# A change to a kernel

A Trainium2 kernel in raw Bass. Each change is traced through the code before it is run; then its result is given, and at the end why.

## The inputs

From the reference program:

~~~python
D_MODEL = 2048
BATCH = 1
SEQ = 512
DEPTH = 1
CHUNK = 64
WINDOW = 128
WINDOW_CHUNKS = WINDOW // CHUNK
ROPE_THETA = 10000.0
EPS = 1e-6
Q_BLOCK = 128
MASK_VALUE = -1e30
A_HEADS = 16
A_KV_HEADS = 2
A_HEAD_DIM = 64
A_WIDTH = A_HEADS * A_HEAD_DIM
B_HEADS = 8
B_Q_LORA = 512
B_KV_LORA = 256
B_NOPE = 128
B_ROPE = 64
B_V = 128
B_WIDTH = B_HEADS * B_V
MIX_WIDTH = A_WIDTH + B_WIDTH
A_Q_COLS = A_WIDTH
A_K_COLS = A_KV_HEADS * A_HEAD_DIM
A_V_COLS = A_KV_HEADS * A_HEAD_DIM
A_G_COLS = A_WIDTH
B_CQ_COLS = B_Q_LORA
B_CKV_COLS = B_KV_LORA
B_KR_COLS = B_ROPE
B_G_COLS = B_WIDTH
IN_COLS = A_Q_COLS + A_K_COLS + A_V_COLS + A_G_COLS + B_CQ_COLS + B_CKV_COLS + B_KR_COLS + B_G_COLS
kernel_name = "hybrid_swa_sink_mla_gated_block"
_drawn_inputs = setup_inputs
def setup_inputs(seed: int = 0) -> dict:
    key = jax.random.key(seed)
    ks = jax.random.split(key, 10)
    f32 = jnp.float32
    x = jax.random.normal(ks[0], (BATCH, SEQ, D_MODEL), f32)
    norm_in_w = 1.0 + 0.02 * jax.random.normal(ks[1], (D_MODEL,), f32)
    w_in = jax.random.normal(ks[2], (D_MODEL, IN_COLS), f32) * D_MODEL ** -0.5
    sinks_a = jax.random.normal(ks[3], (A_HEADS,), f32)
    q_a_norm_w = 1.0 + 0.02 * jax.random.normal(ks[4], (B_Q_LORA,), f32)
    w_q_b = jax.random.normal(ks[5], (B_Q_LORA, B_HEADS * (B_NOPE + B_ROPE)), f32) * B_Q_LORA ** -0.5
    kv_a_norm_w = 1.0 + 0.02 * jax.random.normal(ks[6], (B_KV_LORA,), f32)
    w_kv_b = jax.random.normal(ks[7], (B_KV_LORA, B_HEADS * (B_NOPE + B_V)), f32) * B_KV_LORA ** -0.5
    w_out = jax.random.normal(ks[8], (MIX_WIDTH, D_MODEL), f32) * MIX_WIDTH ** -0.5
    final_norm_w = 1.0 + 0.02 * jax.random.normal(ks[9], (D_MODEL,), f32)
    return {"x": x, "norm_in_w": norm_in_w, "w_in": w_in, "sinks_a": sinks_a,
            "q_a_norm_w": q_a_norm_w, "w_q_b": w_q_b, "kv_a_norm_w": kv_a_norm_w,
            "w_kv_b": w_kv_b, "w_out": w_out, "final_norm_w": final_norm_w}
def setup_inputs(seed=0):
    import zlib
    import numpy as np
    out = dict(_drawn_inputs(seed))
    spreads = {}
    factors = {'norm_in_w': 8.0,
     'sinks_a': 8.0,
     'q_a_norm_w': 8.0,
     'kv_a_norm_w': 8.0,
     'final_norm_w': 2.786}
    for name, (base, spread) in spreads.items():
        noise = np.random.default_rng([zlib.crc32(name.encode()), seed]).standard_normal(out[name].shape)
        drawn = base * np.exp(spread * noise) if base else spread * noise
        out[name] = __import__('jax').numpy.asarray(drawn.astype(out[name].dtype))
    for name, factor in factors.items():
        out[name] = (out[name] * factor).astype(out[name].dtype)
    return out
~~~

## The kernel

This version passes the check below. Parts that the changes do not touch are left out, as marked.

~~~python
from contextlib import ExitStack
import concourse.bass as bass
import numpy as np
from concourse import mybir
ALU = mybir.AluOpType
ACT = mybir.ActivationFunctionType
AX = mybir.AxisListType
F32 = mybir.dt.float32
F32R = mybir.dt.float32r
BF16 = mybir.dt.bfloat16
P = 128
D_MODEL, SEQ = 2048, 512
# ... lines 13 to 19 left out
B_SCALE = (B_NOPE + B_ROPE) ** -0.5
K_IN = D_MODEL // P
TOK = SEQ // P
# ... lines 23 to 26 left out
CE = 1024
# ... lines 28 to 38 left out
VISITS, PART = 16, 512
TILES_DONE = (1, 0, 3, 2)
# ... lines 41 to 71 left out
def build(nc, w_stream, w_pairs, x_t, x_nat, gains, final_w, tables, out):
    with ExitStack() as ctx:
        def sem(name):
            return ctx.enter_context(nc.semaphore(name))
# ... lines 76 to 96 left out
        r_raw, r_hi, r_lo = region(RAW * CE * 4), region(HL * CE * 4), region(HL * CE * 4)
        w_raw = at("w_raw", [P, RAW, CE], F32, r_raw)
        w_hi = at("w_hi", [P, HL, CE], F32R, r_hi)
        w_lo = at("w_lo", [P, HL, CE], F32R, r_lo)
        t_at = [r_x + 56 * KB, r_raw, r_lo + 8 * KB, r_lo]
        t_raw = [at(f"t_raw{n}", [P, 4, PART], F32, o) for n, o in enumerate(t_at)]
# ... lines 103 to 120 left out
        fin = at("fin", [P, TOK, 3], F32, region(64))
# ... lines 122 to 144 left out
        xs = at("xs", [P, 2, CE], F32, r4)
        sq = at("sq", [P, 2, CE], F32, r4 + 8 * KB)
        sq_hi = at("sq_hi", [P, SEQ], F32R, r4 + 10 * KB)
        sq_lo = at("sq_lo", [P, SEQ], F32R, r4 + 12 * KB)
        acc = at("acc", [P, CE], F32, r4 + 16 * KB)
# ... lines 150 to 189 left out
        def part_slots(v, g):
            return slice(2, 4) if g == 1 else slice(1, 2) if v < 8 else slice(0, 2)
# ... lines 192 to 199 left out
        w_landed = [sem(f"w_landed{i}") for i in range(RAW)]
        w_hi_ready, w_lo_ready, w_used = sem("w_hi_ready"), sem("w_lo_ready"), sem("w_used")
        x_landed = [sem(f"x_landed{i}") for i in range(XS)]
        second_landed, w_first, k0_low = sem("second_landed"), sem("w_first"), sem("k0_low")
        x_first, x_hi_ready, x_lo_ready, x_squared, x_summed = sem("x_first"), sem("x_hi_ready"), sem("x_lo_ready"), sem("x_squared"), sem("x_summed")
        gains_landed, tables_landed, rot_landed = sem("gains_landed"), sem("tables_landed"), sem("rot_landed")
        fold_landed, kr_folded = sem("fold_landed"), sem("kr_folded")
        y0_landed, y1_landed, y_landed, fw_landed, fws_landed = sem("y0_landed"), sem("y1_landed"), sem("y_landed"), sem("fw_landed"), sem("fws_landed")
        fw1_landed = sem("fw1_landed")
        t_landed = [sem(f"t_landed{n}") for n in range(4)]
        u_summed, u_high, u_low, p_summed, p_high, p_low = sem("u_summed"), sem("u_high"), sem("u_low"), sem("p_summed"), sem("p_high"), sem("p_low")
        t_summed, t_high, t_used, m_done, y_added = sem("t_summed"), sem("t_high"), sem("t_used"), sem("m_done"), sem("y_added")
        t_low = [sem("t_low0"), sem("t_low1")]
        consts_set = sem("consts_set")
        norm_hi, norm_sum, norm_total, norm_root, norm_recip = sem("norm_hi"), sem("norm_sum"), sem("norm_total"), sem("norm_root"), sem("norm_recip")
        proj_done, proj_evac, gate_evac = sem("proj_done"), sem("proj_evac"), sem("gate_evac")
        rotated, lat_scaled, lat_hi, lat_lo = sem("rotated"), sem("lat_scaled"), sem("lat_hi"), sem("lat_lo")
        v_turned, v_kept, squares = sem("v_turned"), sem("v_kept"), sem("squares")
        a_zeroed, a_q_hi, a_q_lo, a_kv_hi, a_kv_lo = sem("a_zeroed"), sem("a_q_hi"), sem("a_q_lo"), sem("a_kv_hi"), sem("a_kv_lo")
        a_scores, a_summed, a_max, a_shift, a_exp, a_recip, a_probs = sem("a_scores"), sem("a_summed"), sem("a_max"), sem("a_shift"), sem("a_exp"), sem("a_recip"), sem("a_probs")
        a_low = sem("a_low")
        a_turned, a_pt_hi, a_pt_lo, a_pv, a_out = sem("a_turned"), sem("a_pt_hi"), sem("a_pt_lo"), sem("a_pv"), sem("a_out")
        gate_silu, gated = sem("gate_silu"), sem("gated")
        cqs_split, b_hi, b_lo = sem("cqs_split"), sem("b_hi"), sem("b_lo")
        b_rot_evac, b_rot, b_rot_hi, b_rot_lo = sem("b_rot_evac"), sem("b_rot"), sem("b_rot_hi"), sem("b_rot_lo")
        b_low_kept = sem("b_low_kept")
        b_mask, b_scores, b_max, b_exp, b_recip, b_probs = sem("b_mask"), sem("b_scores"), sem("b_max"), sem("b_exp"), sem("b_recip"), sem("b_probs")
        b_turned, b_pt_hi, b_pt_lo, b_pv, b_out = sem("b_turned"), sem("b_pt_hi"), sem("b_pt_lo"), sem("b_pv"), sem("b_out")
        m_hi, m_lo, m_lo_pool = sem("m_hi"), sem("m_lo"), sem("m_lo_pool")
        o_done, o_evac, o_squared, o_gained, o_rest, o_root = sem("o_done"), sem("o_evac"), sem("o_squared"), sem("o_gained"), sem("o_rest"), sem("o_root")
        o_recip, stored = sem("o_recip"), sem("stored")
        left, right = ([sem(f"{side}{t}") for t in range(TOK)] for side in ("left", "right"))
        block = ctx.enter_context(nc.Block())
        @block.sync
        def _(sp):
            sp.dma_start(xs_at[0], w_stream[0, :, :]).then_inc(w_landed[0], 16)
            sp.dma_start(xs_at[1], x_t[0, :, :]).then_inc(second_landed, 16)
            for j in range(1, 8):
                if j == RAW:
                    sp.wait_ge(k0_low, 1)
                elif j > RAW:
                    sp.wait_ge(w_lo_ready, j - 1)
                sp.dma_start(w_raw[:, j % RAW, :], w_stream[j, :, :]).then_inc(w_landed[j % RAW], 16)
                if j >= XS - 1:
                    sp.wait_ge(x_lo_ready, max(1, j - XS + 1))
                    sp.wait_ge(x_squared, max(1, j - XS + 1))
                sp.dma_start(xs_at[(j + 1) % XS], x_t[j, :, :]).then_inc(x_landed[(j + 1) % XS], 16)
            with sp.Fori(0, (CHUNKS - 8) // RAW) as i:
                for s in range(RAW):
                    sp.wait_ge(w_lo_ready, RAW * i + (7 + s))
                    sp.dma_start(w_raw[:, s, :], w_stream[bass.ds(RAW * i + (8 + s), 1), :, :].rearrange("a p c -> (a p) c"))\
                        .then_inc(w_landed[s], 16)
            sp.wait_ge(w_lo_ready, WO0 + 16)
            sp.dma_start(t_raw[1][:, :, :], w_pairs[1, :, :, :]).then_inc(t_landed[1], 16)
            sp.wait_ge(w_used, WO0 + 14)
            sp.dma_start(t_raw[2][:, :, :], w_pairs[2, :, :, :]).then_inc(t_landed[2], 16)
# ... lines 256 to 267 stand in the diff
                sp.dma_start(out[0, P * t:P * t + P, CE:], y[:, t, CE:]).then_inc(stored, 16)
# ... lines 269 to 275 stand in the diff
                pool.wait_ge(w_hi_ready, c + 1)
                pool.tensor_tensor(w_lo[:, s % HL, :], w_raw[:, s % RAW, :], w_hi[:, s % HL, :].bitcast(F32), ALU.subtract)\
                    .then_inc(w_lo_ready, 1)
            def b_tile_low(p, j):
                n, par = 6 * p + SPLIT[j], p % 2
                pool.wait_ge(b_hi, n + 1)
                src = b_tmp[:, n % 2, :]
                if j in (1, 2):
                    dst, hi = vb_lo[par][:, 2 * j - 2:2 * j, :], vb_hi[par][:, 2 * j - 2:2 * j, :]
                    src = src.rearrange("p (a b) -> p a b", a=2)
                else:
                    dst, hi = (kn_lo, kn_hi) if j in (0, 3) else (qn_lo, qn_hi)
                    dst, hi = dst[par][:, j in (3, 6), :], hi[par][:, j in (3, 6), :]
                pool.tensor_tensor(dst, src, hi.bitcast(F32), ALU.subtract).then_inc(b_lo, 1)
            def mixed_low(j):
                pool.wait_ge(m_hi, j + 1)
                if j == 6:
                    pool.wait_ge(b_lo, 6 * PAIRS)
                pool.tensor_tensor(mx_lo[j][:, :, :], mixed[:, 2 * j:2 * j + 2, :], mx_hi[j][:, :, :].bitcast(F32), ALU.subtract)\
                    .then_inc(m_lo_pool, 1)
            b_head = PB0 + AHEAD + 2
            pool.wait_ge(w_lo_ready, 8)
# ... lines 298 to 313 left out
            for ct in range(2):
                pool.wait_ge(gate_silu, 12 + ct + 1)
                pool.wait_ge(a_out, 12 + 5)
                pool.tensor_tensor(mixed[:, 6 + ct, :], mixed[:, 6 + ct, :], gate_tmp[:, ct, :], ALU.mult).then_inc(gated, 1)
# ... lines 318 to 328 left out
                    if p == PAIRS - 1 and f in M_AT:
                        mixed_low(M_AT[f])
                    for c in B_CHUNKS[p].get(f, ()):
                        low_part(PB0 + c, PB0 + c)
            def gained(t, n):
                cols = slice(SEQ * n, SEQ * n + SEQ)
                pool.tensor_tensor(y[:, t, cols], y[:, t, cols], fw[n][:, :], ALU.mult).then_inc(o_gained, 1)
            for c in range(WO0 + 4 + AHEAD, WO0 + 16):
                low_part(c, c)
                if c == WO0 + 12:
                    pool.wait_ge(fw_landed, 16)
                    for t in range(TOK):
                        pool.wait_ge(o_squared, t + 2)
                        gained(t, 0)
            pool.wait_ge(fw1_landed, 16)
            for t in range(TOK):
                pool.wait_ge(o_squared, 4 + t + 2)
                pool.wait_ge(t_low[1], 2 + t)
                gained(t, 1)
            pool.wait_ge(fws_landed, 32)
            pool.wait_ge(t_low[1], 16)
# ... lines 350 to 366 stand in the diff
                act.wait_ge(w_landed[s % RAW], 8 * (c - s % RAW) + 16)
                if not isinstance(c, int) or c >= HL:
                    act.wait_ge(w_used, c - (HL - 1))
                act.activation(w_hi[:, s % HL, :], w_raw[:, s % RAW, :], ACT.Copy).then_inc(w_hi_ready, 1)
            def x_high(j):
                q = (j + 1) % XS
                act.wait_ge(x_landed[q], 16 * ((j + 1) // XS + (q >= 2)))
                for h in range(2):
                    k = 2 * j + h
                    ins = act.activation(x_hi[:, k, :], xs_at[q][:, SEQ * h:SEQ * h + SEQ], ACT.Copy, scale=g_in[:, k:k + 1])
                ins.then_inc(x_hi_ready, 1)
            def x_square(j):
                if j == 0:
                    act.activation(sq_at[0].rearrange("p (a b) -> p a b", a=2), xs[:, :, SEQ:], ACT.Square).then_inc(x_squared, 1)
                else:
                    act.activation(sq_at[j], xs_at[(j + 1) % XS], ACT.Square).then_inc(x_squared, 1)
            act.dma_start(gain[:, :], gains[:, :]).then_inc(gains_landed, 16)
            def preload(func):
                act.activation(preloaded[:, :], eps[:, :], func)
            act.wait_ge(consts_set, 2)
            preload(ACT.Copy)
            act.wait_ge(w_landed[0], 16)
            for u in range(2):
                half = slice(SEQ // 2 * u, SEQ // 2 * u + SEQ // 2)
                act.activation(w_hi[:, 0, half], xs[:, 0, half], ACT.Copy).then_inc(w_first, 1)
            act.wait_ge(second_landed, 16)
            act.activation(w_hi[:, 0, SEQ:], xs[:, 1, 0:SEQ], ACT.Copy).then_inc(w_hi_ready, 1)
            act.wait_ge(gains_landed, 16)
            act.activation(x_hi[:, 1, :], xs[:, 1, SEQ:], ACT.Copy, scale=g_in[:, 1:2]).then_inc(x_hi_ready, 1)
# ... lines 396 to 403 left out
            def root(n, total, width):
                act.wait_ge(norm_total, n)
                act.wait_ge(consts_set, 2)
                act.activation(t2[:, :], total, ACT.Sqrt, bias=eps[:, :], scale=1.0 / width).then_inc(norm_root, 1)
            def a_split_k(t):
                act.wait_ge(a_scores, 4 * t)
                act.activation(k_parts[:, 0, CHUNK:], k_dup[:, t // 2, :], ACT.Copy).then_inc(a_kv_hi, 1)
            def a_split_v(t):
                act.wait_ge(a_pv, 4 * t + 1)
                g = t // 2
                act.activation(va[:, :, 0, :], v_f[:, :, 64 * g:64 * g + 64], ACT.Copy).then_inc(a_kv_hi, 1)
            def a_split_q(t):
                act.wait_ge(a_scores, 4 * t)
                for e in range(2):
                    h = slice(64 * e, 64 * e + 64)
                    act.activation(qs[h, :, :, e, :], mixed[h, 2 * t:2 * t + 2, :].rearrange("p m (c q) -> p m c q", q=CHUNK), ACT.Copy)\
                        .then_inc(a_q_hi, 1)
            for c in range(GT0):
# ... lines 422 to 441 left out
                if c == QA0 + 4:
# ... lines 443 to 446 left out
                    act.activation(ckv_hi[:, :, :], ckv[:, :, :], ACT.Copy).then_inc(lat_hi, 1)
            def a_exps(t, u):
# ... lines 449 to 451 left out
                for k in range(4):
                    act.activation(B[4][:, P * k:P * k + P], pa[:, slot, k, :], ACT.Exp,
                                   bias=st[:, 1, k:k + 1], scale=A_SCALE, accum_out=st[:, 3, k:k + 1])
                act.activation(st[:, 4, :], st[:, 2, :], ACT.Exp).then_inc(a_exp, 1)
            def a_pt_high(t, u):
                act.wait_ge(a_turned, A_QUADS * t + u + 3)
                act.wait_ge(a_pv, A_QUADS * t + u + 1)
                act.activation(pta_hi[:, :], B[6][:, :], ACT.Copy).then_inc(a_pt_hi, 1)
            def a_low_halves(t, i):
                act.wait_ge(a_pv, A_QUADS * t + i + 2)
                by_head = B[7][:, :].rearrange("p (c m e q) -> p e m c q", c=2, m=2, e=2)
                act.activation(o_low[0:64, :, :, :], by_head[64:128, 0], ACT.Copy)
                act.activation(o_low[64:128, :, :, :], by_head[0:64, 1], ACT.Copy).then_inc(a_low, 1)
            for t in range(4):
                for hf in range(17):
# ... lines 467 to 480 left out
                    if hf in LATENT_AT and t == 3:
                        act.wait_ge(w_used, GT0 + 28)
                        k = LATENT_AT[hf]
                        act.activation(cqs_hi[:, k, :], cq[:, k, :], ACT.Copy).then_inc(cqs_split, 1)
# ... lines 485 to 494 left out
            def b_rotary_high(p, h):
                own = slice(64 * h, 64 * h + 64)
                act.wait_ge(b_rot, p + 1)
                act.activation(qr[p % 2][own, h, :], t3[own, :], ACT.Copy, scale=B_SCALE).then_inc(b_rot_hi, 1)
            def b_tile_high(p, j):
                idx, n = PB_TILES * p + TILE_POS[j], 6 * p + SPLIT[j]
                par, bk = p % 2, B[idx % 4]
                scale = B_SCALE if j >= 5 else 1.0
                act.wait_ge(proj_done, T_PB + idx + 1)
                if p > 0:
                    act.wait_ge(b_lo, n - 1)
                    act.activation(b_tmp[:, n % 2, :], bk[:, :], ACT.Copy, scale=scale)
# ... lines 507 to 510 left out
                act.activation(dst, src, ACT.Copy, scale=scale).then_inc(b_hi, 1)
            def b_expo(w):
                u = w % 8
                n = P * (u % 4 + 1)
                if u % 4 == 0:
# ... lines 516 to 519 left out
                    act.activation(low_scores[:, 0:CHUNK], low[:, 0:CHUNK], ACT.Copy).then_inc(b_low_kept, 1)
                    act.activation(low_scores[CHUNK:, CHUNK:], low[CHUNK:, CHUNK:], ACT.Copy).then_inc(b_low_kept, 1)
                act.wait_ge(b_max, w + 1)
                act.activation(B[4 + u % 2][:, 0:n], B[4 + u % 2][:, 0:n], ACT.Exp, bias=st_b[:, u % 4, 0:1], scale=-1.0,
                               accum_out=st_b[:, u % 4, 2:3]).then_inc(b_exp, 1)
            def b_pt_high(w):
# ... lines 526 to 529 left out
                act.activation(ptb_hi[:, 0:i + 1, P * i:P * i + P], turned(w).rearrange("p (a b) -> p a b", a=i + 1),
                               ACT.Copy).then_inc(b_pt_hi, 1)
            def mixed_high(j):
# ... lines 533 to 544 left out
                act.activation(mx_hi[j][:, :, :], mixed[:, 2 * j:2 * j + 2, :], ACT.Copy).then_inc(m_hi, 1)
# ... lines 546 to 585 left out
                                high_part(PB0 + c, PB0 + c)
                        f += 1
            act.wait_ge(b_pv, 9)
            def residual_in(n, landed):
                act.dma_start(y[:, :, SEQ * n:SEQ * n + SEQ], x_nat[0, :, SEQ * n:SEQ * n + SEQ].rearrange("(t p) d -> p t d", p=P)).then_inc(landed, 16)
            def residual_rows(t):
                act.dma_start(y[:, t:t + 2, CE:], x_nat[0, P * t:P * t + 2 * P, CE:].rearrange("(t p) d -> p t d", p=P)).then_inc(y_landed, 16)
            residual_in(0, y0_landed)
            act.dma_start(t_raw[0][:, :, :], w_pairs[0, :, :, :]).then_inc(t_landed[0], 16)
            residual_in(1, y1_landed)
            act.dma_start(fw[0][:, :], final_w[:, 0:SEQ]).then_inc(fw_landed, 16)
            mixed_high(7)
            def square(t, n, i):
                act.wait_ge(o_squared, i + 1)
                c = n if t % 2 or n < 2 else 5 - n
                act.activation(junk[:, :], y[:, t, SEQ * n:SEQ * n + SEQ], ACT.Square, accum_out=sumsq[:, t, c:c + 1]).then_inc(o_squared, 1)
            def unit_high(j):
                act.wait_ge(u_summed, 2 * j + 2)
                act.activation(u_hi[j][:, :, :], u_sum[j % 2][:, :, :], ACT.Copy).then_inc(u_high, 1)
            def pair_high(j):
                act.wait_ge(p_summed, j + 1)
# ... lines 607 to 613 stand in the diff
                    act.wait_ge(w_used, WO0 + 14)
                elif v == 1:
                    act.wait_ge(o_done, 8)
                elif v < 9:
                    act.wait_ge(t_used, 2 * v - 3 + g)
                elif v == 9:
                    act.wait_ge(m_done, 6 if g else 2)
                elif v in (10, 14):
                    act.wait_ge(t_used, v // 2 + 11)
                elif v < 14:
                    act.wait_ge(t_used, 2 * v - 7 + g)
                else:
                    act.wait_ge(t_used, 2 * v - 9 + g)
                s = part_slots(v, g)
                act.activation(high_of(v)[:, s, :], t_raw[v % 4][:, s, :], ACT.Copy).then_inc(t_high, 1)
            act.sem_inc(o_squared, 1)
            high_part(WO0 + 7, WO0 + 7)
            unit_high(0)
            high_part(WO0 + 8, WO0 + 8)
            unit_high(1)
            high_part(WO0 + 9, WO0 + 9)
# ... lines 635 to 651 left out
            act.wait_ge(o_gained, 4)
# ... lines 653 to 665 left out
            for v in range(2, VISITS):
# ... lines 667 to 673 left out
                    pair_high(7)
                if v == 11:
                    act.wait_ge(p_low, 8)
                    for n in range(2, 4):
                        act.dma_start(fw[n][:, :], final_w[:, SEQ * n:SEQ * n + SEQ]).then_inc(fws_landed, 16)
                if v == 10:
                    for q in range(2):
                        act.wait_ge(y_added, 7 + q)
                        square(2 * q + 1, 2, 8 + q)
                    act.activation(preloaded[:, :], eps[:, :], ACT.Sqrt)
            def root(t, rest, squared):
                act.wait_ge(o_rest, 2 * rest)
                act.wait_ge(o_squared, squared + 2)
                act.activation(fin[:, t, 0:1], sumsq[:, t, 3:4], ACT.Sqrt, bias=fin[:, t, 1:2], scale=1.0 / D_MODEL).then_inc(o_root, 1)
            def scale(n, t, blocks):
                act.wait_ge(o_recip, n + 1)
                act.wait_ge(o_gained, 8)
                ys = y[:, t, 0:SEQ * blocks]
                act.activation(ys, ys, ACT.Copy, scale=fin[:, t, 2:3]).then_inc(left[t], blocks)
            def last_square(t, n, i, added):
                act.wait_ge(y_added, added)
# ... lines 695 to 707 stand in the diff
            last_square(2, 3, 14, 18)
            last_square(2, 2, 15, 20)
            root(2, 4, 15)
            for c in range(2):
                act.wait_ge(o_recip, 4)
                act.wait_ge(o_gained, 8)
                ys = y[:, 2, SEQ * c:SEQ * c + SEQ]
                act.activation(ys, ys, ACT.Copy, scale=fin[:, 2, 2:3]).then_inc(left[2], 1)
                act.wait_ge(left[2], c + 1)
                act.dma_start(out[0, 2 * P:3 * P, SEQ * c:SEQ * c + SEQ], ys).then_inc(stored, 16)
        @block.vector
        def _(dve):
            dve.memset(ones[:, :], 1.0).then_inc(consts_set, 1)
            dve.memset(eps[:, :], EPS).then_inc(consts_set, 1)
            dve.memset(v_t[:, 0:CHUNK], 0.0)
            dve.sem_inc(a_pt_lo, 1)
            dve.sem_inc(a_out, 1)
            dve.sem_inc(b_pt_lo, 1)
            dve.sem_inc(b_out, 1)
            dve.sem_inc(o_evac, 4)
            dve.wait_ge(gains_landed, 16)
            dve.tensor_scalar(neg_sinks[:, :], sinks, -1.0, None, ALU.mult).then_inc(consts_set, 1)
# ... lines 730 to 737 left out
            def x_low(k, raw):
                return dve.scalar_tensor_tensor(out=x_lo[:, k, :], in0=raw, scalar=g_in[:, k:k + 1], op0=ALU.mult,
                                                in1=x_hi[:, k, :].bitcast(F32), op1=ALU.subtract)
            dve.wait_ge(w_landed[0], 16)
            for u in range(2):
                half = slice(SEQ // 2 * u, SEQ // 2 * u + SEQ // 2)
                dve.tensor_scalar(x_hi[:, 0, half], xs[:, 0, SEQ + SEQ // 2 * u:SEQ + SEQ // 2 * u + SEQ // 2], g_in[:, 0:1], None, ALU.mult)\
# ... lines 745 to 770 left out
            dve.tensor_tensor(t1[:, :], acc[:, 0:SEQ], acc[:, SEQ:CE], ALU.add).then_inc(norm_hi, 1)
            halves(t1[:, :], t2_r, t3_r, 1).then_inc(norm_sum, 1)
            dve.wait_ge(norm_root, 1)
            dve.reciprocal(rstd[:, :], t2[:, :]).then_inc(norm_recip, 1)
            dve.wait_ge(norm_recip, 1)
            dve.tensor_tensor(cos_r[:, :], cos_r[:, :], rstd[:, :], ALU.mult)
            dve.tensor_tensor(sin_r[:, :], sin_r[:, :], rstd[:, :], ALU.mult).then_inc(consts_set, 1)
            dve.wait_ge(consts_set, 4)
            def rotate_terms(src, cos, sin, count, evac=proj_evac):
                dve.tensor_tensor(t1[:, :], src[:, :], cos[:, :], ALU.mult)
                for q in range(4):
                    o = q ^ 1
                    ins = dve.tensor_tensor(t2[32 * q:32 * q + 32, :], src[32 * o:32 * o + 32, :], sin[32 * q:32 * q + 32, :], ALU.mult)
# ... lines 784 to 792 left out
            dve.tensor_tensor(v_t[:, CHUNK:], B[1][:, :], rstd[:, :], ALU.mult).then_inc(proj_evac, 1)
            for j in range(CKV_T):
                dve.wait_ge(proj_done, 3 + j)
                dve.tensor_tensor(ckv[:, j, :], B[2 + j][:, :], rstd[:, :], ALU.mult).then_inc(proj_evac, 1)
            for j in range(CQ_T):
                dve.wait_ge(proj_done, T_CQ + 1 + j)
                dve.tensor_tensor(cq[:, j, :], B[4 + j][:, :], rstd[:, :], ALU.mult).then_inc(proj_evac, 1)
            dve.wait_ge(squares, 3)
            dve.tensor_tensor(t3[:, :], sq[:, 0, 0:SEQ], sq[:, 0, SEQ:CE], ALU.add).then_inc(norm_hi, 1)
# ... lines 802 to 805 left out
            dve.tensor_tensor(sq[:, 0, 0:SEQ], sq[:, 1, 0:SEQ], sq[:, 1, SEQ:CE], ALU.add).then_inc(norm_hi, 1)
            halves(sq[:, 0, 0:SEQ], sq_hi, sq_lo, 3).then_inc(norm_sum, 1)
            dve.wait_ge(norm_root, 2)
            dve.reciprocal(t3[:, :], t2[:, :]).then_inc(norm_recip, 1)
            dve.wait_ge(norm_recip, 2)
            for j in range(CKV_T):
                ins = dve.scalar_tensor_tensor(out=ckv[:, j, :], in0=ckv[:, j, :], scalar=g_kv[:, j:j + 1], op0=ALU.mult,
                                               in1=t3[:, :], op1=ALU.mult)
# ... lines 814 to 816 left out
            dve.reciprocal(t3[:, :], t2[:, :]).then_inc(norm_recip, 1)
            dve.wait_ge(norm_recip, 3)
            for j in range(CQ_T):
                ins = dve.scalar_tensor_tensor(out=cq[:, j, :], in0=cq[:, j, :], scalar=g_q[:, j:j + 1], op0=ALU.mult,
                                               in1=t3[:, :], op1=ALU.mult)
# ... lines 822 to 850 left out
            def a_maxima(t, u):
# ... lines 852 to 867 left out
                dve.scalar_tensor_tensor(out=st[:, 1, :], in0=st[:, 0, :], scalar=-A_SCALE, op0=ALU.mult,
# ... lines 869 to 871 left out
            def a_normalise(t, u):
# ... lines 873 to 877 left out
                dve.reciprocal(st[:, 5, :], st[:, 5, :]).then_inc(a_recip, 1)
                dve.wait_ge(a_recip, 2 * n + 2)
                dve.tensor_tensor(pa[:, slot, :, :], B[4][:, :].rearrange("p (a b) -> p a b", a=4), st[:, 5, :].unsqueeze(2).to_broadcast([P, 4, P]), ALU.mult)\
# ... lines 881 to 884 left out
            def a_take(t, i):
                dve.wait_ge(a_low, A_QUADS * t + i + 1)
                by_head = B[7][:, :].rearrange("p (c m e q) -> p e m c q", c=2, m=2, e=2)
                for e in range(2):
                    h = slice(64 * e, 64 * e + 64)
# ... lines 890 to 900 left out
            def a_split_q(t):
                for e in range(2):
                    h, o = slice(64 * e, 64 * e + 64), slice(64 - 64 * e, 128 - 64 * e)
# ... lines 904 to 907 left out
            def gate(t):
                for ct in range(2):
                    dve.wait_ge(gate_silu, 4 * t + ct + 1)
                    dve.wait_ge(a_out, 4 * t + 5)
                    dve.tensor_tensor(mixed[:, 2 * t + ct, :], mixed[:, 2 * t + ct, :], gate_tmp[:, ct, :], ALU.mult).then_inc(gated, 1)
# ... lines 913 to 918 left out
            for t in range(4):
# ... lines 920 to 943 left out
                for ct in range(4):
# ... lines 945 to 948 left out
                    dve.tensor_tensor(dst, B[ct][:, :], rstd[:, :], ALU.mult).then_inc(gate_evac, 1)
                    if ct == 1:
                        a_take(t, AT_PV[t][16])
            def b_rotary(p, part):
# ... lines 953 to 958 left out
                if part < 4:
                    o = part ^ 1
                    dve.tensor_tensor(t2[32 * part:32 * part + 32, :], bk[32 * o:32 * o + 32, :], sin_b[own][32 * part:32 * part + 32, :], ALU.mult)
                elif part == 4:
                    dve.tensor_tensor(t1[:, :], bk[:, :], cos_b[own][:, :], ALU.mult).then_inc(b_rot_evac, 1)
# ... lines 964 to 966 left out
            def b_tile_low(j):
                par, bk = 0, B[TILE_POS[j] % 4]
                dve.wait_ge(b_hi, SPLIT[j] + 1)
                if j >= 5:
                    hi, lo = qn_hi[0][:, j - 5, :], qn_lo[0][:, j - 5, :]
                    dve.scalar_tensor_tensor(out=lo, in0=bk[:, :], scalar=B_SCALE, op0=ALU.mult, in1=hi.bitcast(F32), op1=ALU.subtract)\
# ... lines 973 to 979 left out
            def b_rotary_low(p, h):
                own, other = slice(64 * h, 64 * h + 64), slice(64 - 64 * h, 128 - 64 * h)
                dve.wait_ge(b_rot_hi, 2 * p + h + 1)
                dve.scalar_tensor_tensor(out=qr[p % 2][other, h, :], in0=t3[own, :], scalar=B_SCALE, op0=ALU.mult,
# ... lines 984 to 993 left out
            def b_normalise(w):
# ... lines 995 to 997 left out
                dve.reciprocal(st_b[:, u % 4, 3:4], st_b[:, u % 4, 2:3]).then_inc(b_recip, 1)
                dve.wait_ge(b_recip, w + 1)
                dve.wait_ge(b_turned, w + 1)
                dve.tensor_scalar(pb[:, u % 4, 0:n], B[4 + u % 2][:, 0:n], st_b[:, u % 4, 3:4], None, ALU.mult).then_inc(b_probs, 1)
# ... lines 1002 to 1006 left out
            def b_take(head):
                dve.wait_ge(b_pv, head + 2)
                m = mixed[:, A_TILES + head, :]
                dve.tensor_tensor(m, B[7][:, :], m, ALU.mult).then_inc(b_out, 1)
# ... lines 1011 to 1070 left out
            dve.tensor_tensor(mx_lo[7][:, :, :], mixed[:, 14:16, :], mx_hi[7][:, :, :].bitcast(F32), ALU.subtract).then_inc(m_lo, 1)
            def unit_sums(j):
                if j >= 2:
                    dve.wait_ge(u_low, j - 1)
                even, odd = by_tile(mixed, 2 * j), by_tile(mixed, 2 * j + 1)
                dve.tensor_tensor(u_sum[j % 2][:, 0:2, :].rearrange("p n (q c) -> p n q c", q=2), even.rearrange("p q e c -> p e q c"),
                                  odd[:, :, 1, :].unsqueeze(1).to_broadcast([P, 2, 2, P]), ALU.add).then_inc(u_summed, 1)
                dve.tensor_tensor(u_sum[j % 2][:, 2, :].rearrange("p (q c) -> p q c", q=2), even[:, :, 0, :], odd[:, :, 0, :], ALU.add).then_inc(u_summed, 1)
            def unit_low(j):
                dve.wait_ge(u_high, j + 1)
                dve.tensor_tensor(u_lo[j][:, :, :], u_sum[j % 2][:, :, :], u_hi[j][:, :, :].bitcast(F32), ALU.subtract).then_inc(u_low, 1)
            def pair_sums(j):
                if j < 7:
                    dve.wait_ge(w_used, WO0 + 9 + j)
                else:
                    dve.wait_ge(o_done, 8)
                if j >= 2:
                    dve.wait_ge(p_low, j - 1)
                both = mixed[:, 2 * j:2 * j + 2, :].rearrange("p k (q e c) -> p k q e c", q=2, e=2)
                dve.tensor_tensor(p_sum[:, j % 2, :, :, :], both[:, :, :, 1, :], both[:, :, :, 0, :], ALU.subtract).then_inc(p_summed, 1)
            def pair_low(j):
                dve.wait_ge(p_high, j + 1)
# ... lines 1093 to 1099 stand in the diff
                    dve.tensor_tensor(raw[:, 2:4, :], raw[:, 2:4, :], raw[:, 0:2, :], ALU.add).then_inc(t_summed, 1)
                    dve.wait_ge(t_summed, 2 * v - 7)
                    dve.tensor_tensor(raw[:, 0, :], raw[:, 0, :], raw[:, 1, :], ALU.add).then_inc(t_summed, 1)
            def part_low(v, g):
                dve.wait_ge(t_high, 2 * v + g + 1)
                if g == 0 and v < 8:
                    dve.wait_ge(t_summed, v + 1)
                s = part_slots(v, g)
                dve.tensor_tensor(t_lo[v % 4][:, s, :], t_raw[v % 4][:, s, :], high_of(v)[:, s, :].bitcast(F32), ALU.subtract).then_inc(t_low[g], 1)
            def residual(n, t):
                dve.wait_ge(o_done, 4 * n + (t + 1))
                ys = y[:, t, SEQ * n:SEQ * n + SEQ]
                dve.tensor_tensor(ys, B[t][:, :], ys, ALU.add).then_inc(o_evac, 1)
            def add(t, n, bk, done, after=0, op=ALU.add):
                dve.wait_ge(m_done, done)
                if after:
                    dve.wait_ge(y_added, after)
                ys = y[:, t, SEQ * n:SEQ * n + SEQ]
                dve.tensor_tensor(ys, ys, B[bk][:, :], op).then_inc(y_added, 1)
            unit_sums(0)
            unit_sums(1)
            unit_low(0)
# ... lines 1122 to 1176 left out
            part_low(9, 1)
            part_sums(10)
            pair_low(7)
            for v in range(10, VISITS):
                part_low(v, 0)
                if v < VISITS - 1:
                    part_sums(v + 1)
                part_low(v, 1)
            def rest(rank, t, squared):
                dve.wait_ge(o_squared, squared)
                dve.reduce_sum(fin[:, t, 0:1], sumsq[:, t, 0:3], AX.X).then_inc(o_rest, 1)
                dve.wait_ge(o_rest, 2 * rank - 1)
                dve.tensor_scalar(fin[:, t, 1:2], fin[:, t, 0:1], 1.0 / D_MODEL, EPS, ALU.mult, ALU.add).then_inc(o_rest, 1)
            def reciprocal(n, t):
                dve.wait_ge(o_root, n + 1)
                dve.reciprocal(fin[:, t, 2:3], fin[:, t, 0:1]).then_inc(o_recip, 1)
            def scale_gain(n, t, c):
                dve.wait_ge(o_recip, n + 1)
                ys = y[:, t, SEQ * c:SEQ * c + SEQ]
                dve.scalar_tensor_tensor(out=ys, in0=ys, scalar=fin[:, t, 2:3], op0=ALU.mult, in1=fw[c][:, :], op1=ALU.mult).then_inc(right[t], 1)
            def scale(n, t, c, gains):
# ... lines 1198 to 1204 stand in the diff
            add(1, 3, 4, 7, 2)
            add(1, 3, 6, 8, 9)
# ... lines 1207 to 1228 stand in the diff
        @block.tensor
        def _(pe):
            def three(dst, ah, al, bh, bl, start, stop, frees_chunk=False, goes_on=False):
                ins = pe.matmul(dst, ah, bh, start=start, stop=False, skip_group_check=goes_on)
                if frees_chunk:
                    ins.then_inc(w_used, int(frees_chunk))
                pe.matmul(dst, al, bh, start=False, stop=False, skip_group_check=goes_on)
                return pe.matmul(dst, ah, bl, start=False, stop=stop, skip_group_check=goes_on)
            def columns(s, banks, tiles, ks, frees_chunk, width=SEQ):
                for ct in tiles:
                    for n, k in enumerate(ks):
                        o = width * n + P * ct
                        ins = three(B[banks[ct]][:, :], w_hi[:, s % HL, o:o + P], w_lo[:, s % HL, o:o + P],
                                    x_hi[:, k, :], x_lo[:, k, :], k == 0, k == K_IN - 1, frees_chunk and ct == tiles[0] and n == 0)
                    if ks[-1] == K_IN - 1:
                        ins.then_inc(proj_done, 1)
            def rotary_key(half):
                for n in range(8):
                    k, both = 8 * half + n, w_hi[:, (KR0 + half) % HL, P * n:P * n + P]
                    ins = pe.matmul(B[4][:, :], both, x_hi[:, k, :], start=k == 0, stop=False)
                    if n == 0:
# ... lines 1250 to 1260 left out
            for ct in range(4):
                if ct % 2 == 0:
                    pe.wait_ge(w_first, ct // 2 + 1)
                for u in range(2):
                    half = slice(SEQ // 2 * u, SEQ // 2 * u + SEQ // 2)
# ... lines 1266 to 1349 left out
            def a_score(t, u):
# ... lines 1351 to 1354 left out
                for c in range(2):
                    keys = slice(CHUNK * (2 * u + c), CHUNK * (2 * u + c) + P)
# ... lines 1357 to 1370 left out
            def a_product(t, i):
# ... lines 1372 to 1377 left out
                for c in range(2):
                    v, of_chunk = va[:, 2 * i + c, :, :].rearrange("p a b -> p (a b)"), slice(2 * P * c, 2 * P * c + 2 * P)
# ... lines 1380 to 1441 left out
            def b_score(w):
# ... lines 1443 to 1450 left out
                q = slice(P * i, P * i + P)
# ... lines 1452 to 1472 left out
            def b_product(head):
# ... lines 1474 to 1478 left out
                for kt in range(TOK):
                    v = slice(P * h, P * h + P)
# ... lines 1481 to 1542 left out
            def s_kept(j, q, k, e):
                at_tile = slice(P * (2 * q + e), P * (2 * q + e) + P)
# ... lines 1545 to 1549 left out
            def m5(v, q):
                return m(v, q, 2, s5(v - 8, q), 1, v == 8)
            def m6(v, q):
                return m(v, q, 6, s_kept(v - 8, q, 0, 1), 2)
            def m7(v, q):
                return m(v, q, 0, s_kept(v - 8, q, 1, 0), 3)
            for v in range(8):
# ... lines 1557 to 1560 left out
                for q in range(2):
                    ins = m(v, q, 4, s2(v, q), 1, v == 0)
                    if v == 7:
                        ins.then_inc(m_done, 1)
                if v < 7:
                    ins.then_inc(t_used, 1)
# ... lines 1567 to 1569 left out
                for q in range(2):
                    ins = m(v, q, 6, s_kept(v, q, 0, 0), 2, v == 0)
                    if v == 7:
                        ins.then_inc(m_done, 1)
                if v == 0:
                    pe.wait_ge(o_evac, 10)
                for q in range(2):
                    ins = m(v, q, 0, s_kept(v, q, 1, 1), 3, v == 0)
                    if v == 7:
                        ins.then_inc(m_done, 1)
                if v < 7:
                    ins.then_inc(t_used, 1)
            for v in range(8, 13):
# ... lines 1583 to 1586 left out
                for q in range(2):
                    m5(v, q)
                for q in range(2):
                    if v == 8:
                        pe.wait_ge(y_added, 2 * q + 2)
                    ins = m1(v, q)
                ins.then_inc(t_used, 1)
                pe.wait_ge(t_low[1], v + 1)
                pe.wait_ge(p_low, v - 7)
                for q in range(2):
                    if v == 8:
                        pe.wait_ge(y_added, q + 5)
                    m6(v, q)
                for q in range(2):
                    if v == 8:
                        pe.wait_ge(y_added, q + 7)
                    ins = m7(v, q)
                ins.then_inc(t_used, 1)
            def last_of_pair(ins, v):
                if v == 15:
                    ins.then_inc(m_done, 1)
            for v in range(13, 16):
                pe.wait_ge(t_low[0], v + 1)
                last_of_pair(m1(v, 0), v)
                if v < 15:
                    m5(v, 0)
# ... lines 1613 to 1621 stand in the diff
def laid_out_weights(w_in, w_q_b, w_kv_b, w_out):
    def cols(*parts):
        return np.concatenate(parts, axis=1)
    def chunked(w, ks):
        k, c = w.shape
        return w.reshape(k // (P * ks), ks, P, c).transpose(0, 2, 1, 3).reshape(-1, P, ks * c)
    a_w, kv_w = A_HEADS * A_DIM, A_KV_HEADS * A_DIM
    o = np.cumsum([0, a_w, kv_w, kv_w, a_w, Q_LORA, KV_LORA, B_ROPE, B_HEADS * B_V])
    a_q, a_k, a_v, a_g, b_cq, b_ckv, b_kr, b_g = (w_in[:, o[i]:o[i + 1]] for i in range(8))
    first_q = chunked(a_q[:, 0:SEQ], 2)
    stream = [chunked(cols(a_k, a_v, b_ckv), 2), chunked(b_cq, 2), first_q[:KR_AT], chunked(cols(b_kr, b_kr), 8), first_q[KR_AT:],
              chunked(a_q[:, SEQ:], 2)]
    for t in range(4):
        c = slice(2 * P * t, 2 * P * t + 2 * P)
        stream.append(chunked(cols(a_g[:, c], b_g[:, c]), 2))
    q = w_q_b.reshape(Q_LORA, B_HEADS, B_NOPE + B_ROPE)
    kv = w_kv_b.reshape(KV_LORA, B_HEADS, B_NOPE + B_V)
    pad = np.zeros((1, P, CE // 2), w_q_b.dtype)
    for p in range(B_HEADS // 2):
        h = slice(2 * p, 2 * p + 2)
        kn = chunked(kv[:, h, :B_NOPE].reshape(KV_LORA, -1), 2)
        v = chunked(kv[:, h, B_NOPE:].reshape(KV_LORA, -1), 2)
# ... lines 1644 to 1649 left out
    assert stream.shape == (CHUNKS, P, CE)
# ... lines 1651 to 1665 left out
def kernel(x, norm_in_w, w_in, sinks_a, q_a_norm_w, w_q_b, kv_a_norm_w, w_kv_b, w_out, final_norm_w):
# ... lines 1667 to 1670 left out
    arrays = {
        "w_stream": laid_out_weights(w_in, w_q_b, w_kv_b, w_out),
        "w_pairs": laid_out_pairs(w_out),
        "x_t": np.ascontiguousarray(x[0].T.reshape(8, 2, P, SEQ).transpose(0, 2, 1, 3).reshape(8, P, CE)),
# ... lines 1675 to 1690 left out
~~~

## The check

Each version is built for the chip and then run in the instruction-level simulator with its race detector on. The run must end, and the outputs must be finite and agree with the reference within bounds. A version can fail by a data race, a semaphore race, a deadlock, NaN or inf, wrong values, a read of memory that it has not written, or a refusal by the build. The simulator fills memory that was never written with NaN and refuses most reads of bytes that still belong to an earlier tile. The race detector takes semaphore waits and drains, with what follows from them, as order. Queue order serves between TensorE's matmuls and transposes, except in the row-tile case below; on another engine it does not order a compute instruction's write after an earlier compute instruction's read, whatever the distance. It also counts as data races, when nothing orders them, two engines on one PSUM bank and 32-partition quadrant, reads included; two matmuls from different row tiles of one tiling mode into one bank and quadrant; and two Pool instructions in which different Q7 cores both read or both write the same 16 partitions, the cores being counted from each operand's start partition. A wait on an engine's compute instruction covers its earlier compute instructions. Most reads of SBUF or PSUM bytes last written under another tensor's name are refused, padding included.

## Change 1, to the kernel above

~~~diff
--- before.py
+++ after.py
@@ -256,12 +256,19 @@
             sp.wait_ge(o_done, 8)
             sp.dma_start(t_raw[3][:, :, :], w_pairs[3, :, :, :]).then_inc(t_landed[3], 16)
             for v in range(4, VISITS):
-                if v == 11:
-                    sp.wait_ge(m_done, 6)
-                else:
-                    sp.wait_ge(t_used, 2 * v - 6 if v < 11 else 2 * v - 8)
-                sp.dma_start(t_raw[v % 4][:, :, :], w_pairs[v, :, :, :]).then_inc(t_landed[v % 4], 16)
-            for t in TILES_DONE[:3]:
+                for g in range(2):
+                    if v == 11:
+                        sp.wait_ge(m_done, 6 if g else 2)
+                    else:
+                        sp.wait_ge(t_used, (2 * v - 7 if v < 11 else 2 * v - 9) + g)
+                    two = slice(2 * g, 2 * g + 2)
+                    sp.dma_start(t_raw[v % 4][:, two, :], w_pairs[v, :, two, :]).then_inc(t_landed[v % 4], 16)
+            for c in range(2):
+                sp.wait_ge(left[1], c + 1)
+                sp.dma_start(out[0, P:2 * P, SEQ * c:SEQ * c + SEQ], y[:, 1, SEQ * c:SEQ * c + SEQ]).then_inc(stored, 16)
+            sp.wait_ge(right[1], 2)
+            sp.dma_start(out[0, P:2 * P, CE:], y[:, 1, CE:]).then_inc(stored, 16)
+            for t in TILES_DONE[1:3]:
                 sp.wait_ge(left[t], 2)
                 sp.dma_start(out[0, P * t:P * t + P, 0:CE], y[:, t, 0:CE]).then_inc(stored, 16)
                 sp.wait_ge(right[t], 2)
@@ -269,7 +276,7 @@
             for c in (2, 3):
                 sp.wait_ge(right[2], c - 1)
                 sp.dma_start(out[0, 2 * P:3 * P, SEQ * c:SEQ * c + SEQ], y[:, 2, SEQ * c:SEQ * c + SEQ]).then_inc(stored, 16)
-            sp.wait_ge(stored, 16 * 10)
+            sp.wait_ge(stored, 16 * 11)
         @block.gpsimd
         def _(pool):
             def low_part(c, s):
@@ -350,17 +357,18 @@
             for q in range(2):
                 pool.wait_ge(o_squared, 8 + q + 2)
                 gained(2 * q + 1, 2)
-            pool.wait_ge(o_squared, 13)
-            gained(0, 3)
             def scale(n, t, c, gains, side):
                 pool.wait_ge(o_recip, n + 1)
                 pool.wait_ge(o_gained, gains)
                 ys = y[:, t, SEQ * c:SEQ * c + SEQ]
                 pool.tensor_tensor(ys, ys, fin[:, t, 2:3].to_broadcast([P, SEQ]), ALU.mult).then_inc(side[t], 1)
+            scale(0, 1, 1, 8, left)
+            scale(0, 1, 2, 9, right)
+            pool.wait_ge(o_squared, 13)
+            gained(0, 3)
+            scale(1, 0, 3, 11, right)
             pool.wait_ge(y_added, 18)
-            scale(1, 0, 3, 11, right)
-            pool.wait_ge(y_added, 19)
-            scale(2, 3, 1, 8, left)
+            scale(2, 3, 2, 10, right)
         @block.scalar
         def _(act):
             def high_part(c, s):
@@ -607,7 +615,7 @@
                 act.activation(dead(mx_hi[j]), p_sum[:, j % 2, :, :, :], ACT.Copy).then_inc(p_high, 1)
             def part_high(v, g):
                 if g == 0 and v < 8:
-                    act.wait_ge(t_landed[v % 4], 16 * (v // 4) + 16)
+                    act.wait_ge(t_landed[v % 4], 32 * (v // 4) + 16)
                 else:
                     act.wait_ge(t_summed, v + 1 if v < 8 else 2 * v - 6 - (g == 1))
                 if v == 0:
@@ -695,13 +703,11 @@
                 square(t, n, i)
             last_square(1, 3, 10, 10)
             root(1, 1, 10)
-            scale(0, 1, 2)
-            act.wait_ge(o_gained, 9)
-            act.activation(y[:, 1, 2 * SEQ:3 * SEQ], y[:, 1, 2 * SEQ:3 * SEQ], ACT.Copy, scale=fin[:, 1, 2:3]).then_inc(right[1], 1)
+            scale(0, 1, 1)
             last_square(0, 3, 11, 12)
             last_square(0, 2, 12, 14)
             root(0, 3, 12)
-            scale(1, 0, 2)
+            scale(1, 0, 1)
             last_square(3, 3, 13, 17)
             root(3, 2, 13)
             scale(2, 3, 1)
@@ -1093,7 +1099,7 @@
                 dve.tensor_tensor(dead(mx_lo[j]), p_sum[:, j % 2, :, :, :], dead(mx_hi[j]).bitcast(F32), ALU.subtract).then_inc(p_low, 1)
             def part_sums(v):
                 raw = t_raw[v % 4]
-                dve.wait_ge(t_landed[v % 4], 16 * (v // 4) + 16)
+                dve.wait_ge(t_landed[v % 4], 32 * (v // 4) + 16)
                 if v < 8:
                     dve.tensor_tensor(raw[:, 2:4, :], raw[:, 0:2, :], raw[:, 2:4, :], ALU.subtract).then_inc(t_summed, 1)
                 else:
@@ -1198,7 +1204,7 @@
                 dve.wait_ge(o_recip, n + 1)
                 dve.wait_ge(o_gained, gains)
                 ys = y[:, t, SEQ * c:SEQ * c + SEQ]
-                dve.tensor_scalar(ys, ys, fin[:, t, 2:3], None, ALU.mult).then_inc(right[t], 1)
+                dve.tensor_scalar(ys, ys, fin[:, t, 2:3], None, ALU.mult).then_inc(left[t], 1)
             dve.wait_ge(fws_landed, 32)
             rest(1, 1, 10)
             rest(2, 3, 11)
@@ -1207,22 +1213,23 @@
             add(0, 2, 4, 7)
             add(0, 3, 2, 9, 5)
             reciprocal(0, 1)
-            scale_gain(0, 1, 3)
             add(0, 2, 2, 9, 11, op=ALU.subtract)
             add(0, 2, 0, 10, 13, op=ALU.subtract)
+            scale_gain(0, 1, 3)
+            rest(3, 0, 13)
             add(2, 2, 5, 11)
+            reciprocal(1, 0)
+            scale(1, 0, 1, 8)
             add(3, 3, 5, 11, 4)
-            rest(3, 0, 13)
             add(3, 3, 7, 12, 16)
-            reciprocal(1, 0)
             scale_gain(1, 0, 2)
             add(2, 3, 3, 13, 6)
+            reciprocal(2, 3)
+            scale(2, 3, 1, 8)
             add(2, 2, 3, 13, 15, op=ALU.subtract)
-            reciprocal(2, 3)
             add(2, 2, 1, 14, 19, op=ALU.subtract)
+            rest(4, 2, 16)
             scale_gain(2, 3, 3)
-            rest(4, 2, 16)
-            scale(2, 3, 2, 10)
             reciprocal(3, 2)
             scale_gain(3, 2, 2)
             scale_gain(3, 2, 3)
@@ -1613,9 +1620,11 @@
                 pe.wait_ge(t_low[1], v + 1)
                 pe.wait_ge(p_low, v - 7)
                 last_of_pair(m6(v, 0), v)
-                if v == 15:
-                    last_of_pair(m5(v, 0), v)
-                last_of_pair(m7(v, 0), v)
+                if v == 13:
+                    m7(v, 0)
+            m7(14, 0)
+            last_of_pair(m5(15, 0), 15)
+            last_of_pair(m7(15, 0), 15)
             for product in (m1, m6, m5, m7):
                 for v in range(13, 16):
                     last_of_pair(product(v, 1), v)
~~~

### Trace

1. The diff, hunk by hunk.
- SP: each weight load for v = 4..15 becomes two loads of slots 0:2 and 2:4 of `t_raw[v % 4]`. Tile 1 is stored in three pieces (block 0, block 1, upper half), and the final `stored` count becomes 16*11.
- Pool: adds `scale(0, 1, 1, 8, left)` and `scale(0, 1, 2, 9, right)` before `gained(0, 3)`. Tile 0 block 3 no longer waits for `y_added` 18, and tile 3 moves from block 1 to block 2.
- ACT `part_high` and DVE `part_sums`: the `t_landed` threshold is now 32*(v//4)+16.
- ACT tail: `scale` covers one block for tiles 1 and 0, and its own scaling of tile 1 block 2 is gone.
- DVE `scale`: increments `left[t]` instead of `right[t]`.
- DVE tail: reordered, with block 1 of tiles 0 and 3 added.
- PE: `m7(14, 0)` moves after `m6(15, 0)`.

2. `t_landed` counts. Buffer 0 takes v = 0 (16), then v = 4 (two loads, 48), v = 8 (80) and v = 12 (112). The thresholds are 16, 48, 80 and 112. Each is the full sum of all loads issued so far, so no partial completion can pass for it. Buffer 3 gives the same for v = 3, 7, 11, 15.

3. Are slots 0:2 free when the first half load starts? For v = 4 the wait is `t_used` 1. In the v' = 0 pass that increment follows the slot-1 products. Their low part comes from `part_low(0, 0)`, which waits on `t_high` and on `t_summed` 1, so every read of `raw[:, 0:2]` is over. The PE wait itself, in lines 1557 to 1560, is left out. The second half waits for 2, after the products on slots 2 and 3.
 v = 10 waits 13 and 14, the two increments of v' = 6. v = 11 waits `m_done` 2, then 6. In the v' = 7 pass `m_done` reaches 2 on slot 1 and 6 after banks 6 and 0, which are the values `part_high` uses too.
 v = 12 waits 15 and 16, and v = 15 waits 21 and 22. The loop over v' = 8..12 takes `t_used` from 14 to 24, so all are reachable. For v' >= 8, `part_low(v', 0)` follows a `t_high` that waited on both sums, so `raw[:, 0:2]` has no reader left.

4. PE order. `m_done` for v = 15, half 0, still goes m1 7, m6 8, m5 9, m7 10, then 11 to 14 for half 1. `m7(14, 0)` now comes after `t_low[1]` 16 and before `m7(15, 0)` in bank 0. DVE reads bank 4 at 7 and bank 6 at 8, while PE is in banks 0 and 2. Bank 0 is read at 10. No v = 18 load replaces the v = 14 operands. That move holds.

5. `y_added` values. After the two tile-1 adds the count is 10. The new order gives (0,2,4) 11, (0,3,2) 12, (0,2,2) 13, (0,2,0) 14, (2,2,5) 15, (3,3,5) 16, (3,3,7) 17, (2,3,3) 18, (2,2,3) 19, (2,2,1) 20. The `last_square` thresholds 10, 12, 14, 17, 18, 20 keep their meaning.

6. Can the DVE reorder deadlock? `rest(3, 0, 13)` needs `o_squared` 13, given by `last_square(0, 3, 11, 12)`, and 12 has been reached. `reciprocal(1, 0)` needs `root(0, 3, 12)`, hence `y_added` 14 and `o_rest` 6, both present. `reciprocal(2, 3)` needs 17, and DVE is at 18. `rest(4, 2, 16)` needs `last_square(2, 3, 14, 18)`, which follows ACT's `scale(2, 3, 1)` with `o_recip` 3. `reciprocal(3, 2)` needs 20 and `o_rest` 8. No cycle appears.

7. Who scales each block?
- Tile 1: ACT 0, Pool 1 and 2, DVE 3.
- Tile 0: ACT 0, DVE 1 and 2, Pool 3.
- Tile 3: ACT 0, DVE 1 and 3, Pool 2.
- Tile 2: ACT 0 and 1, DVE 2 and 3.
Each is scaled once. Pool's blocks carry their gains: `o_gained` 8 covers blocks 0 and 1, 9 is (1,2), 10 is (3,2) and 11 is (0,3). DVE's `scale_gain` blocks apply `fw` themselves.
 `left[t]` and `right[t]` reach 2 for every tile. Stores number 3 + 2 + 2 + 2 on SP and 2 on ACT, which is 11.

8. Which increments meet each store wait? For tiles 0 and 3, SP waits for the full 2 on `left` and on `right`, so every contributor is needed. For tile 2, `left[2]` comes from ACT alone in block order, and `right[2]` from DVE alone.
 For tile 1 the new code is `sp.wait_ge(left[1], c + 1)` with a store of block c. The increments of `left[1]` are ACT's `.then_inc(left[t], blocks)` from `scale(0, 1, 1)` for block 0, and Pool's `.then_inc(side[t], 1)` from `scale(0, 1, 1, 8, left)` for block 1.

9. Does anything order those two? ACT waits for `o_recip` 1 and `o_gained` 8. Pool waits for `o_recip` 1 and `o_gained` 8, and its earlier `gained(1, 2)` and `gained(3, 2)` need only `o_squared` 10 and 11. ACT's `o_squared` is 12 before its root, so Pool can already be waiting at `o_recip`. Neither engine waits for the other's scaling.
 `left[1] >= 1` can therefore be met by Pool's increment, with block 1 done and block 0 not. SP would then issue the store of `y[:, 1, 0:SEQ]` while ACT is still writing it. The upstream architecture note in the Trainium skill ("The Big Picture") says engines run in parallel and synchronise only through semaphores, so equal start conditions give no completion order.

10. How does it surface? ACT's 512-element activation may well finish before Pool's two-input operation, so values may come out right on the simulated timing. The wait at 1 is still ambiguous between two unordered increments. The early read of block 0 happens only on the schedule where Pool is first.

11. Other new accesses, briefly. Pool operands are SBUF only. `y[:, 1, 2 * SEQ:3 * SEQ]` is read after `o_gained` 9, and `fin[:, 1, 2:3]` after `o_recip` 1. DVE's `scale(2, 3, 1, 8)` reads after `o_recip` 3. The upper-half store waits for both of its contributors.

12. Weighing. The half loads, the PE move and the DVE order are consistent. The one fault is the wait `left[1] >= 1`, which ACT's or Pool's increment can satisfy. It is present on every schedule as an ambiguous wait and only on some as an early read. The forecast is a semaphore race.

Verdict before the run: it fails with a semaphore race (chance of passing: 6 in 100).

### Result

The version failed with a semaphore race.

~~~text
SemaphoreRace: SP (I-292) waits for semaphore $212 left1 >= 1, which can be met by Activation (I-1593) (incremented it to 1) and also by Pool (I-516) (incremented it to 2): on hardware the wait may pass after either.
~~~

## Trying a fix

Steps 8 and 9 found it: `$212 left1` is `left[1]`, I-292 is SP's wait with `c` at 0, I-1593 is ACT's block 0 scaling and I-516 is Pool's block 1 scaling. A repair gives Pool's block its own semaphore, keeping both stores and both scalings independent.

~~~diff
--- before.py
+++ after.py
@@ -230,4 +230,5 @@
         o_recip, stored = sem("o_recip"), sem("stored")
         left, right = ([sem(f"{side}{t}") for t in range(TOK)] for side in ("left", "right"))
+        pool_left = {1: sem("pool_left1")}
         block = ctx.enter_context(nc.Block())
         @block.sync
@@ -265,5 +266,5 @@
                     sp.dma_start(t_raw[v % 4][:, two, :], w_pairs[v, :, two, :]).then_inc(t_landed[v % 4], 16)
             for c in range(2):
-                sp.wait_ge(left[1], c + 1)
+                sp.wait_ge((left, pool_left)[c][1], 1)
                 sp.dma_start(out[0, P:2 * P, SEQ * c:SEQ * c + SEQ], y[:, 1, SEQ * c:SEQ * c + SEQ]).then_inc(stored, 16)
             sp.wait_ge(right[1], 2)
@@ -363,5 +364,5 @@
                 ys = y[:, t, SEQ * c:SEQ * c + SEQ]
                 pool.tensor_tensor(ys, ys, fin[:, t, 2:3].to_broadcast([P, SEQ]), ALU.mult).then_inc(side[t], 1)
-            scale(0, 1, 1, 8, left)
+            scale(0, 1, 1, 8, pool_left)
             scale(0, 1, 2, 9, right)
             pool.wait_ge(o_squared, 13)
~~~

`left[1]` now gets only ACT's increment and `pool_left[1]` only Pool's, so each wait for 1 names one producer and its block. The other waits on `left` and `right` take both contributors or one engine in order, and `stored` still reaches 11 increments. The new risks are one more semaphore, whose total rests on `$212` leaving room under 256, and a fault that this refusal hid in the half loads or the reordered tail. Both look small. Chance of passing: 88 in 100.

The patched version passed the check.

The run confirms that one producer behind each partial wait removes the semaphore race, and that one more semaphore fits. The patch cures the fault: it adds no order between ACT's and Pool's scalings, and tile 1 is still stored in three pieces. It gives up only that semaphore. The half loads, PE move and new order passed together, no hunk was tested alone, and the patched version was not run on a chip.

## Why change 1 failed

The deciding rule comes from the message: a wait for less than the full count must not be open to either of two increments that nothing orders. An increment that a wait does not count is safe if it is ordered after the wait or after the increments counted. The kernel before the change had ACT's `scale(0, 1, 2)` as the sole contributor to `left[1]`, adding 2 at once, and SP waited for 2. `right[1]` had two contributors but was waited for at its full 2.

A chip could be harmed (not run). Engines synchronise only through semaphores, as the Trainium skill's "The Big Picture" says, so a Pool-first finish lets the store read block 0 before its scaling is complete.

The trace in hindsight. The forecast was right and for the real cause. Step 9 decided it, but its "need only `o_squared` 10 and 11" leaves out Pool's earlier waits for `fws_landed` 32 and `t_low[1]` 16. DVE has passed `fws_landed` 32 and run `part_low(15, 1)` before `reciprocal(0, 1)`, so neither orders Pool after ACT's scaling, and Pool may already stand at `o_recip` when the count arrives. Recounted: `y_added` 11 to 20, `t_used` 14 to 24, `m_done` 7 to 14, 11 stores. Step 4 is inexact in one place: after `m_done` 7 PE still runs `m6(15, 0)` in bank 6, so DVE's read of bank 4 can meet PE there as well as in banks 0 and 2. That is still another bank, so its conclusion stands. The message's counts agree with step 10's guess that ACT's increment came first in simulation, and the ambiguity was reported all the same. Step 3 names the PE wait in lines 1557 to 1560 as left out; its claim for v' >= 8 also rests on left-out PE waits, in lines 1583 to 1586. Step 5's starting count of 10 leans on earlier adds that are not printed, though `add(1, 3, 6, 8, 9)`, which waits for `y_added` 9, agrees with it.

To carry over. When a store is split so that a wait drops from a semaphore's full count to a partial one, list every engine that increments it. If two do, each adding 1, the partial count says which block is ready only when each increment it leaves out is ordered after the wait or after the increments it counts.
